# Transformer block with convolution branch, top-k attention, cross-attention and feed-forward

A Trainium2 kernel in Tile, and a series of changes to it. Each change is traced through the code, then its result is given.

The kernel issues its work in code order under `tc.manual_schedule()`, and semaphores are generated from the tracked reads and writes of each tile. Weight chunks are streamed in the order of `STREAM`; for all but `conv` 0, ScalarE copies them into a high part, VectorE subtracts to get a low part, and TensorE sums three products of high and low parts into PSUM banks. Side work runs as generators in `chains`, which `tick` advances by one step per call, and many convolution taps wait in `fill` until the priced VectorE time falls behind the priced TensorE time. Pools with a fixed number of slots per tag hold the tiles: 6 for `highs` and `lows`, 2 for `w4`, 12 for `t8`, and 2, 4 and 2 PSUM banks for `mm`, `acc` and `aux`. The tile `picked` holds the key-selection scores, the two additive masks in `bias` and the index keys `ki2`.

## The inputs

The reference program's inputs, by name, type and shape:

~~~text
x: float32 [1, 256, 1024]
mem: float32 [1, 256, 1024]
norm_mix_g: float32 [1, 1024]
w_in: float32 [1, 1024, 7752]
b_gate: float32 [1, 2048]
conv_w: float32 [1, 31, 1024]
conv_b: float32 [1, 1024]
conv_ln_g: float32 [1, 1024]
conv_ln_b: float32 [1, 1024]
w_conv_out: float32 [1, 1024, 1024]
w_attn_out: float32 [1, 1024, 1024]
w_mix_out: float32 [1, 1024, 1024]
norm_x_g: float32 [1, 1024]
norm_mem_g: float32 [1, 1024]
wx_q: float32 [1, 1024, 512]
wx_kv: float32 [1, 1024, 1024]
wx_o: float32 [1, 512, 1024]
norm_ffn_g: float32 [1, 1024]
w_ff1: float32 [1, 1024, 4096]
w_ff2: float32 [1, 4096, 1024]
norm_final_g: float32 [1024]
~~~

## The kernel

This version passes the check below. Parts that the changes do not touch are left out, as marked.

~~~python
from contextlib import ExitStack
import concourse.bass as bass
import concourse.tile as tile
from concourse import mybir
from concourse.masks import make_identity
from concourse._compat import with_exitstack
F32 = mybir.dt.float32
F32R = mybir.dt.float32r
BF16 = mybir.dt.bfloat16
AF = mybir.ActivationFunctionType
ALU = mybir.AluOpType
AX = mybir.AxisListType
PSUM = bass.MemoryType.PSUM
P = 128
D = 1024
S = 256
KT = D // P
EPS = 1e-6
TAPS = 31
NH = 8
HD = 128
XH = 4
K_TOP = 64
FREE = K_TOP
IDX_SCALE = float((8 ** -0.5) * (64 ** -0.5))
ATT_SCALE = float(HD ** -0.5)
NEG_FILL = -1.0e38
NEG_TAKEN = -3.4e38
NEG_BIAS = -1.0e30
STREAM = (
    [("conv", i) for i in range(4)]
    + [("qi", i) for i in range(2)]
    + [("ki", 0)]
    + [("conv", i) for i in range(4, 8)]
    + [("gc", i) for i in range(4)]
    + [("ga", i) for i in range(4)]
# ... lines 37 to 49 left out
INDEX = {c: n for n, c in enumerate(c for c in STREAM if c[0] != "ki")}
NK = 72
N_CHUNK = KT * S
HALVES = 6
EARLY = (3,)
QUADS = 12
BY_DMA = 3
PACE = 5
WHOLE = (("conv", 0),)
SEVEN = tuple(range(1, 14))
JOINED = 14
WIDE = (0, *range(4, 13))
ADDED = (4, 6, 8, 10, 11, 12, 13)
ALL_ADDED = 13
FIRST = STREAM.index(("f1", 2))
BY_HALVES = ()
class Counted:
    def __init__(self, engine, price):
        self.engine, self.price, self.total = engine, price, 0.0
    def __getattr__(self, name):
        fn = getattr(self.engine, name)
        def call(*args, **kwargs):
            out = kwargs["out"] if "out" in kwargs else args[0]
            n = 1
            for d in out.shape[1:]:
                n *= d
            self.total += self.price(n, args, kwargs)
            return fn(*args, **kwargs)
        return call
class Parts:
    def __init__(self, tiles):
        self.tiles = tiles
    def of(self, part, kt, n):
        t = self.tiles[kt // 4][:, kt % 4 : kt % 4 + n, part, :]
        return t[:, 0, :] if n == 1 else t
    def behind(self, kt, row):
        return self.tiles[kt // 4][:, kt % 4, :, row:]
    def high(self, kt, n=1):
        return self.of(0, kt, n)
    def low(self, kt, n=1):
        return self.of(1, kt, n)
    def both(self, kt):
        return self.tiles[kt // 4][:, kt % 4, :, :].rearrange("p a n -> p (a n)")
def pe_price(n, args, kwargs):
    return n / 2.4 * (1 if args[1].dtype == F32R else 4)
def dve_price(n, args, kwargs):
    pointer = any(isinstance(a, bass.AP) and a.shape[-1] == 1 for a in list(args[2:]) + list(kwargs.values()))
    return n / 0.96 + (125 if pointer else 70)
@with_exitstack
def block_kernel(ctx, tc, x, xt, mem, memt, wst, wki, vecs, convw, gout, out):
    nc = tc.nc
    ctx.enter_context(tc.manual_schedule())
    pe = Counted(nc.tensor, pe_price)
    dve = Counted(nc.vector, dve_price)
    act = nc.scalar.activation
    cst = ctx.enter_context(tc.tile_pool(name="cst", bufs=1))
    big = ctx.enter_context(tc.tile_pool(name="big", bufs=1))
    raws = ctx.enter_context(tc.tile_pool(name="raws", bufs=3))
    highs = ctx.enter_context(tc.tile_pool(name="highs", bufs=HALVES))
    lows = ctx.enter_context(tc.tile_pool(name="lows", bufs=HALVES))
    work = ctx.enter_context(tc.tile_pool(name="work", bufs=2))
    small = ctx.enter_context(tc.tile_pool(name="small", bufs=4))
    psum = ctx.enter_context(tc.tile_pool(name="psum", bufs=2, space=PSUM))
    def t8(name, dt=F32, shape=(P, KT, S)):
        return big.tile(list(shape), dt, tag="t8", bufs=12, name=name)
    def parts_t8(name, nkt=KT):
        return Parts([t8(f"{name}{c}", F32R, (P, 4, 2, S)) for c in range(nkt // 4)])
    def w2(name, dt=F32, shape=(P, 512)):
        return work.tile(list(shape), dt, tag="w2", bufs=8, name=name)
    def w4(name, dt=F32, shape=(P, KT, P)):
        return work.tile(list(shape), dt, tag="w4", bufs=2, name=name)
    def bank(tag, bufs, name):
        return psum.tile([P, 512], F32, tag=tag, bufs=bufs, name=name)
    def ps_mm(name):
        return bank("mm", 2, name)
    def ps_acc(name):
        return bank("acc", 4, name)
    def ps_aux(name):
        return bank("aux", 2, name)
    mm_turn = [1]
    def ps_turn(name):
        mm_turn[0] += 1
        return (ps_mm if mm_turn[0] % 2 else ps_acc)(name)
    prepared, whole, elsewhere = {}, {}, set()
    order = [c for c, key in enumerate(STREAM) if key[0] != "f1" or key[1] < 3]
    early = set(EARLY)
    raw_of, landed, sums_of = {}, set(), {}
# ... lines 137 to 147 left out
    def load(parts=1):
# ... lines 149 to 152 left out
        fetch(c, t8(f"raw{c}", F32, (P, N_CHUNK)) if c in early else raws.tile([P, N_CHUNK], F32, tag="raw", name=f"raw{c}"),
# ... lines 154 to 168 left out
        elif c == FIRST:
            high_jobs.extend(last_jobs())
    def release(key, c, q, last):
        if key[0] == "f1" and key[1] > 1:
            i = 4 if key[1] == 2 else key[1] + 1
            if key[1] != 3 and i < 16:
                fetch(STREAM.index(("f1", i)), raw_of[FIRST], 2, q)
        elif last and c not in early:
            load()
# ... lines 178 to 187 left out
        def of(kind, i):
            return jobs_of(STREAM.index((kind, i)))
# ... lines 190 to 197 left out
    class Stage:
        def __init__(self, key, high, steps=(), slot=True, needs=None):
            self.key, self.high, self.steps, self.slot, self.needs = key, high, list(steps), slot, needs
            if not slot:
                elsewhere.add(key)
        def here(self):
            return self.needs in landed
        def step(self):
            self.steps.pop(0)()
    def seven(key, c):
        def b():
            return raw_of[c].rearrange("p (k h n) -> p k h n", k=2, h=2)
        def flat():
            return raw_of[c].rearrange("p (j n) -> p j n", j=4)
# ... lines 212 to 219 left out
        def inner(j):
            t = sums[0]
            if key[1] != ALL_ADDED:
                dve.tensor_tensor(out=t[:, j, :], in0=t[:, j - 1, :], in1=flat()[:, 2 * j - 4, :], op=ALU.add)
            if j == 3:
                release(key, c, 1, True)
        def stage(name, src_of, n, steps=()):
            def high():
                src = src_of()
                if steps:
                    both = t8(f"{name}{c}", F32R, (P, 2, 2, 512))
                    hi, lo = both[:, 0], both[:, 1]
                else:
                    hi = highs.tile([P, N_CHUNK // 2], F32R, tag="hi", name=f"hi{c}{name}")
                    lo = lows.tile([P, N_CHUNK // 2], F32R, tag="lo", name=f"lo{c}{name}")
                    hi, lo = (w[:, : n * 512].rearrange("p (j n) -> p j n", j=n) for w in (hi, lo))
                act(hi, src, AF.Copy)
                def low():
                    dve.tensor_tensor(out=lo, in0=src, in1=hi.bitcast(F32), op=ALU.subtract)
                    prepared[(*key, name)] = (hi, lo)
                low_jobs.append(low)
            return Stage((*key, name), high, steps, not steps, (key, 0))
        return [stage("left", lambda: b()[:, :, 0, :], 2), stage("last", lambda: flat()[:, 3:4, :], 1),
                stage("outer", lambda: sums[0][:, 0:2, :], 2, (outer,)),
                stage("inner", lambda: sums[0][:, 2:4, :], 2, (lambda: inner(2), lambda: inner(3)))]
    def high(key, c, ns, q, last):
        raw, n = raw_of[c], ns.stop - ns.start
        if (*key, q) in elsewhere:
            both = t8(f"both{c}_{q}", F32R, (P, 2, n))
            hi, lo = both[:, 0, :], both[:, 1, :]
        else:
            hi = highs.tile([P, N_CHUNK // 2], F32R, tag="hi", name=f"hi{c}_{q}")[:, :n]
            lo = lows.tile([P, N_CHUNK // 2], F32R, tag="lo", name=f"lo{c}_{q}")[:, :n]
        act(hi, raw[:, ns], AF.Copy)
        def low():
            dve.tensor_tensor(out=lo, in0=raw[:, ns], in1=hi.bitcast(F32), op=ALU.subtract)
            prepared[(*key, q)] = (hi, lo)
            release(key, c, q, last)
        low_jobs.append(low)
    def split_high():
        if high_jobs and high_jobs[0].here() and (not high_jobs[0].slot or nsplit[0] - nused[0] < HALVES - held[0]):
            job = high_jobs.pop(0)
            nsplit[0] += job.slot
            while job.steps:
                job.step()
            job.high()
    def split_low():
        if low_jobs:
            low_jobs.pop(0)()
        for job in high_jobs[:3]:
            if job.steps and job.here():
                job.step()
                break
    nsplit, nused, held = [0], [0], [1]
    def weights(kind, i, half, kt):
        key = (kind, i, half)
        while key not in prepared:
            split_high()
            split_low()
        nused[0] += key not in elsewhere
        return [w if kt is None else w.rearrange("p (k n) -> p k n", k=kt) for w in prepared.pop(key)]
    chains, fours, fill, turn, done, ended = [], [], [], [0], [], []
    added = [(1, 5000)] * 5 + [(2, 5000)] * 2 + [(2, 2500), (3, 3000)] * 5 + [(3, 5000)] * 8
    shifts = [*range(20, 13, -1), *(s for s in range(13, 8, -1) for _ in range(2)), *range(8, 0, -1)]
    add_next, ready, held_back = [0.0], {}, []
    def add_some():
        if added and added[0][0] in ready and pe.total >= add_next[0]:
            pair, pause = added.pop(0)
            add_next[0] = pe.total + pause
            ready[pair]()
            if pair not in [p for p, _ in added]:
                held_back.append((pe.total + 10000, pair))
        if held_back and pe.total >= held_back[0][0]:
            fill.extend(queues.pop(held_back.pop(0)[1]))
    def split_ahead():
        split_low()
        split_high()
    def tick():
        for c in list(chains):
            if next(c, "end") == "end":
                chains.remove(c)
        while (len(fill) > 1 or (fill and (len(ended) > 5 or nused[0] < 5))) and dve.total < pe.total - (1000 if len(done) < 4 else 0):
            fill_one()
        if fours and next(fours[0], "end") == "end":
            fours.clear()
        dve.total = max(dve.total, pe.total - 2000)
        add_some()
    def fill_one():
        some = [q for q in fill[:3] if q is not turn[0]] or fill
        q = some[0] if len(some[0]) < 10 and len(fill) > 3 else max(some, key=len)
        turn[0] = q
        q.pop(0)()
        if not q:
            fill.remove(q)
    def finish(chain):
        while chain in chains:
            tick()
    def start(gen):
        chains.append(gen)
        return gen
    def split(hi, lo, src):
        act(hi, src, AF.Copy)
        dve.tensor_tensor(out=lo, in0=src, in1=hi.bitcast(F32), op=ALU.subtract)
    def mm3(ps, ah, al, bh, bl, start, stop):
        pe.matmul(ps, ah, bh, start=start, stop=False)
        pe.matmul(ps, ah, bl, start=False, stop=False)
        pe.matmul(ps, al, bh, start=False, stop=stop)
    def mm_b(ps, wh, wl, x2, kt, start, stop):
        mm3(ps, wh, wl, x2.high(kt), x2.low(kt), start, stop)
    def tile_b(ps, w, x2, kts=range(KT), wide=False, late=False, back=False):
        ps = ps[: w[0].shape[2]]
        def lows(last):
            for kt in kts:
                pe.matmul(ps[:, S:], w[1][:, kt, :], x2.high(kt), start=False, stop=last and kt == KT - 1)
        if wide and not late:
            for kt in kts:
                pe.matmul(ps, w[0][:, kt, :], x2.both(kt), start=kt == 0, stop=back and kt == KT - 1)
                if back and kt == 0:
                    lows(False)
            if not back:
                lows(True)
            return
        for kt in kts:
            wh, wl = w[0][:, kt, :], w[1][:, kt, :]
            if not wide:
                mm_b(ps[:, :S], wh, wl, x2, kt, kt == 0, kt == KT - 1)
            elif kt == 0:
                pe.matmul(ps, wh, x2.both(kt), start=True, stop=False)
                pe.matmul(ps[:, S:], wl, x2.high(kt), start=False, stop=False)
            else:
                pe.matmul(ps[:, S:], wl, x2.high(kt), start=False, stop=False)
                pe.matmul(ps, wh, x2.both(kt), start=False, stop=kt == KT - 1)
    back = [False]
    def is_wide(kind, ct):
        return kind in ("f1", "qi", "gc", "ga", "ao", "xk", "q", "k") or (kind in ("mix", "co") and ct < 6)
    def tile_behind(ps, w, x2, row, back=False):
        both = ps.rearrange("p (a n) -> p a n", a=2)
        def lows(last):
            for kt in range(KT):
                pe.matmul(both[:, 1, row:], w[1][:, kt, :], x2.high(kt)[:, row:], start=False, stop=last and kt == KT - 1)
        for kt in range(KT):
            lo = row
            pe.matmul(both[:, :, lo:], w[0][:, kt, :], x2.behind(kt, lo), start=kt == 0, stop=back and kt == KT - 1)
            if back and kt == 0:
                lows(False)
        if not back:
            lows(True)
    def form_b(kind, i, x2, after, ps_of=ps_mm):
        for ct in range(2):
            w = weights(kind, i, ct, KT)
            if (kind, i, ct) != ("mix", 3, 1):
                split_ahead()
            ps = ps_of(f"ps_{kind}{i}{ct}")
            wide = is_wide(kind, 2 * i + ct)
            tile_b(ps, w, x2, wide=wide, back=back[0])
            back[0] = wide and not back[0]
            after(2 * i + ct, ps if wide else ps[:, :S])
            tick()
    def form_b_late(kind, i, x2, after, cuts=(KT - 1,), ps_of=None):
        ws, banks = [], []
        held[0] = 2
        for ct in range(2):
            ws.append(weights(kind, i, ct, KT))
            split_ahead()
            banks.append((ps_of or ps_mm)(f"ps_{kind}{i}{ct}"))
            tile_b(banks[ct], ws[ct], x2, range(cuts[0]), is_wide(kind, 2 * i + ct), True)
        for lo, hi in zip(cuts, (*cuts[1:], KT)):
            for ct in range(2):
                tile_b(banks[ct], ws[ct], x2, range(lo, hi), is_wide(kind, 2 * i + ct), True)
        for ct in range(2):
            after(2 * i + ct, banks[ct] if is_wide(kind, 2 * i + ct) else banks[ct][:, :S])
            tick()
        held[0] = 1
    def merge(dst, ps):
        act(dst, ps[:, S:], AF.Copy)
        yield
        dve.tensor_tensor(out=dst, in0=ps[:, :S], in1=dst, op=ALU.add)
    def merge_now(dst, ps):
        for _ in merge(dst, ps):
            pass
    def copy_out(dst, ps, now=False):
        if ps.shape[1] == S:
            act(dst, ps, AF.Copy)
        elif now:
            merge_now(dst, ps)
        else:
            start(merge(dst, ps))
    def copy_to(dst):
        return lambda ct, ps: copy_out(dst[:, ct, :], ps)
    g_first = cst.tile([P, KT], F32, name="g_first")
    nc.scalar.dma_start(g_first, vecs[:, 5 * KT : 6 * KT])
# ... lines 411 to 413 left out
    vec = cst.tile([P, 72], F32, name="vec")
    nc.gpsimd.dma_start(vec, vecs)
    bgc, bga, cvb, lng, lnb, g_mix, g_mem, g_x, g_ffn = (vec[:, 8 * j : 8 * j + 8] for j in range(9))
    cw = cst.tile([P, KT, TAPS], F32, name="cw")
# ... lines 418 to 421 left out
    zero = w2("zero")
    nc.vector.memset(zero, 0.0)
    zero_r = w4("zero_r", F32R, (P, 512))
    nc.vector.tensor_copy(zero_r, zero)
    ident = cst.tile([P, P], F32, name="ident")
    make_identity(nc, ident)
    half = cst.tile([P, 2], F32, name="half")
    nc.gpsimd.memset(half, -0.5)
    onesd = cst.tile([P, P], F32, name="onesd")
    nc.gpsimd.memset(onesd, 1.0 / D)
    table = cst.tile([P, 1], F32, name="table")
    nc.gpsimd.memset(table, 0.0)
    picked = w4("picked", F32, (P, D))
    ki2 = picked[:, 3 * S :]
    nc.vector.memset(picked[:FREE, :P], 0.0)
    nc.scalar.activation(half, half, AF.Sigmoid, bias=0.0, scale=0.0)
    nc.gpsimd.memset(half, -0.5)
    ps = ps_aux("ps_warm")
    for j in range(5):
        nc.tensor.matmul(ps, zero_r[:, :P], zero_r, start=True, stop=True)
    def power(ms, name):
        rs = small.tile([P, 2], F32, tag="rs", name=f"rs_{name}")
        nc.gpsimd.tensor_tensor(out=rs, in0=ms, in1=half, op=ALU.pow)
        return rs
    def row_square(src, rb, ss):
        junk = w2(f"junk_{src.name if hasattr(src, 'name') else ''}{rb}", BF16, (P, D))
        act(junk, src[:, rb, :], AF.Square, accum_out=ss[:, rb : rb + 1])
    def rsqrt(sums, name):
        ps = ps_aux(f"ps_{name}")
        for rb in range(2):
            pe.matmul(ps[:, 2 * rb : 2 * rb + 2], sums[:, rb * P : rb * P + P], onesd[:, :2], start=True, stop=True)
        ms = small.tile([P, 2], F32, tag="ms", name=f"ms_{name}")
        dve.tensor_scalar(ms, ps[:, :4].rearrange("p (r t) -> p r t", r=2)[:, :, 0], EPS, None, ALU.add)
        return power(ms, name)
    def spread(cols, name):
        ps = ps_aux(f"ps_{name}")
        for rb in range(2):
            pe.transpose(ps[:, rb * P : rb * P + P], cols[:, rb : rb + 1].to_broadcast([P, P]), ident)
        return ps[:, :S]
    n2 = parts_t8("n_p")
    n_f = t8("n_f")
    ss = small.tile([P, 2], F32, tag="ss", name="ss_n")
    ptn = [ps_acc(f"pt_n{c}") for c in range(4)]
    xg = t8("xg")
    ss2 = small.tile([P, 2], F32, tag="ss2", name="ss2_n")
# ... lines 467 to 475 left out
    dve.tensor_tensor_reduce(out=n_f[:, 0:2, :].rearrange("p k s -> p (k s)"), in0=x_rm[:, 1, D // 2 :],
                             in1=x_rm[:, 1, D // 2 :], scale=1.0 / D, scalar=EPS, op0=ALU.mult, op1=ALU.add,
                             accum_out=ss2[:, 1:2])
    dve.tensor_tensor(out=ss, in0=ss, in1=ss2, op=ALU.add)
    rs_n = power(ss, "n")
    for kt in range(KT):
        src = ptn[kt // 2][:, (kt % 2) * S : (kt % 2) * S + S]
        if kt in (4, 6):
            dve.tensor_scalar(xg[:, kt, :], src, g_first[:, kt : kt + 1], None, ALU.mult)
        else:
            act(xg[:, kt, :], src, AF.Copy, scale=g_first[:, kt : kt + 1])
    first = whole["conv", 0]
    ps_first = ps_mm("ps_conv00")
    def first_products(kts):
        for kt in kts:
            pe.matmul(ps_first[:, :S], first[:, kt, :], xg[:, kt, :], start=kt == 0, stop=kt == KT - 1)
    first_products(range(2))
    rsb_n = spread(rs_n, "rsb_n")
    rsb = w2("rsb", F32, (P, S))
    for lo, hi in ((0, 1), (1, 2), (2, 4), (4, 6), (6, 8)):
        dve.tensor_tensor(out=n_f[:, lo:hi, :], in0=xg[:, lo:hi, :],
                          in1=rsb_n.unsqueeze(1).to_broadcast([P, hi - lo, S]), op=ALU.mult)
    for c in range(0, KT, 2):
        split(n2.high(c, 2), n2.low(c, 2), n_f[:, c : c + 2, :])
        if c == 2:
            act(rsb, rsb_n, AF.Copy)
    split_high()
    split_high()
    pe.total = dve.total = 0.0
    mem2 = parts_t8("mem_p")
    rs_m = cst.tile([P, 2], F32, name="rs_m")
    mrb = cst.tile([P, S], F32, name="mrb")
    def memory():
        mem_rm = t8("mem_rm", F32, (P, 2, D))
        mem_t = t8("mem_t")
        nc.sync.dma_start(mem_rm, mem.rearrange("(r p) d -> p r d", p=P))
        nc.sync.dma_start(mem_t, memt)
        yield
        yield
        yield
        ss = small.tile([P, 2], F32, tag="ss", name="ss_m")
        for rb in range(2):
            row_square(mem_rm, rb, ss)
            yield
        dve.tensor_scalar(ss, ss, 1.0 / D, EPS, ALU.mult, ALU.add)
        nc.gpsimd.tensor_tensor(out=rs_m, in0=ss, in1=half, op=ALU.pow)
        yield
        for kt in range(KT + 1):
            if kt < KT:
                act(mem2.high(kt), mem_t[:, kt, :], AF.Copy, scale=g_mem[:, kt : kt + 1])
            if kt > 0:
                j = kt - 1
                dve.scalar_tensor_tensor(out=mem2.low(j), in0=mem_t[:, j, :], scalar=g_mem[:, j : j + 1],
                                         in1=mem2.high(j).bitcast(F32), op0=ALU.mult, op1=ALU.subtract)
            yield
        act(mrb, spread(rs_m, "mrb"), AF.Copy)
    u = t8("u")
    acc = t8("acc")
    usum = cst.tile([P, S], F32, tag="sums", bufs=2, name="usum")
    def tap(t, s):
        def go():
            j = TAPS - 1 - s
            if s == 0:
                act(acc[:, t, :], u[:, t, :], AF.Identity, scale=cw[:, t, j : j + 1], bias=cvb[:, t : t + 1])
            else:
                dve.scalar_tensor_tensor(out=acc[:, t, s:], in0=u[:, t, : S - s], scalar=cw[:, t, j : j + 1],
                                         in1=acc[:, t, s:], op0=ALU.mult, op1=ALU.add)
        return go
    def settled(t):
        done.append(t)
        if len(done) == KT:
            norms.append(start(layer_norm()))
        if len(done) > 1:
            dve.tensor_tensor(out=usum, in0=usum if len(done) > 2 else acc[:, done[0], :],
                              in1=acc[:, t, :], op=ALU.add)
    def last_tap(t):
        def go():
            ended.append(t)
            if t // 4 not in by_four:
                settled(t)
        return go
    by_four = {1: range(31 - QUADS, 31)}
    def four_tiles(g):
        ts, taps = slice(4 * g, 4 * g + 4), by_four[g]
        sums = w4(f"four{g}", F32, (P, 4, S))
        ring = t8(f"ring{g}", F32, (P, 2, 4, S))
        for n, s in enumerate(taps):
            dst = ring[:, n % 2, :, s:] if n else sums[:, :, s:]
            for t in range(4):
                act(dst[:, t, :], u[:, 4 * g + t, : S - s], AF.Copy, scale=cw[:, 4 * g + t, TAPS - 1 - s : TAPS - s])
                if (4 * n + t) % PACE != PACE - 1:
                    yield
            if 0 < n < QUADS - BY_DMA:
                dve.tensor_tensor(out=sums[:, :, s:], in0=sums[:, :, s:], in1=dst, op=ALU.add)
            elif n:
                nc.gpsimd.dma_start(sums[:, :, s:], dst, accum_op=ALU.add)
        s = taps[0]
        for _ in range(4 if BY_DMA else 1):
            yield
        while added or held_back:
            yield
        dve.tensor_tensor(out=acc[:, ts, s:], in0=acc[:, ts, s:], in1=sums[:, :, s:], op=ALU.add)
        del by_four[g]
        for t in ended:
            if t // 4 == g:
                settled(t)
# ... lines 582 to 595 left out
    def conv_tile(i, half):
        key = ("conv", i)
        w = weights("conv", i, half, KT) if key not in WHOLE else None
        split_ahead()
        if (i, half) == (0, 0):
            first_products(range(2, KT))
            return ps_first
        ps = (ps_turn if i > 0 else ps_mm)(f"ps_conv{i}{half}")
        if w:
            tile_b(ps, w, n2, wide=i > 0, back=back[0])
            back[0] = i > 0 and not back[0]
        else:
            for kt in range(KT):
                pe.matmul(ps[:, :S], whole[key][:, half * KT + kt, :], xg[:, kt, :], start=kt == 0, stop=kt == KT - 1)
        return ps
    def conv_in(i):
# ... lines 612 to 615 left out
        else:
            dve.tensor_tensor(out=sg, in0=psg[:, :S], in1=rsb, op=ALU.mult)
        act(sg, sg, AF.Sigmoid)
        tick()
        psa = conv_tile(i, 1)
        if i:
            merge_now(u[:, i, :], psa)
        else:
            dve.tensor_tensor(out=sg, in0=sg, in1=rsb, op=ALU.mult)
        dve.tensor_tensor(out=u[:, i, :], in0=u[:, i, :] if i else psa[:, :S], in1=sg, op=ALU.mult)
        tick()
        tap(i, 0)()
        queue = [tap(i, s) for s in range(1, TAPS) if s not in (*delays.get(i // 2, ()), *by_four.get(i // 4, ()))]
        queue.append(last_tap(i))
        if i // 2 not in delays:
            fill.append(queue)
        else:
            queues.setdefault(i // 2, []).append(queue)
            if i % 2:
                delay = iter(delays[i // 2])
                ready[i // 2] = lambda: add_tap(i // 2, next(delay))
        if ("conv", i) in WHOLE:
            split_low()
            load()
    for i in range(4):
        conv_in(i)
        if i == 1:
            start(memory())
    qi_t = t8("qi_t", F32, (P, 4, S))
    def query_part(dst, ps):
        both = ps.rearrange("p (a n) -> p a n", a=2)[:, :, FREE:]
        act(dst, both[:, 1, :], AF.Copy)
        yield
        dve.tensor_tensor(out=dst, in0=both[:, 0, :], in1=dst, op=ALU.add)
    for ct in range(4):
        w = weights("qi", ct // 2, ct % 2, KT)
        split_low()
        if ct < 3:
            split_high()
        ps = ps_turn(f"ps_qi{ct}")
        tile_behind(ps, w, n2, FREE, ct % 2 == 1)
        start(query_part(qi_t[:, ct, FREE:], ps))
        if ct == 2:
            dve.memset(qi_t[:, :, :FREE], 0.0)
        tick()
    assert not back[0]
    wk = weights("ki", 0, 0, KT)
    split_ahead()
    ps = ps_mm("ps_ki")
    tile_b(ps, wk, n2)
    for j in range(2):
        act(ki2[j * 64 : j * 64 + 64, :], ps[:64, :S], AF.Copy)
    wi_t = w2("wi_t", F32, (P, S))
    act(wi_t[64:NK, :], ps[64:NK, :S], AF.Copy, scale=IDX_SCALE)
    tick()
    wi = cst.tile([P, 2, 8], F32, name="wi")
    bias = [picked[:, :P], picked[:, P : 3 * P]]
    def causal(t, qb, value):
        tail = t[:, qb * P :]
        nc.gpsimd.affine_select(out=tail, in_=tail, pattern=[[-1, P]], compare_op=ALU.is_ge, fill=value,
                                base=0, channel_multiplier=1)
    def choose(qb, score):
        def turn(r):
            def go():
                m8 = small.tile([P, 8], F32, tag="m8", name=f"m8_{qb}_{r}")
                dve.max(out=m8, in_=score)
                dve.match_replace(out=score, in_to_replace=m8, in_values=score, imm_value=NEG_TAKEN)
                dve.total += 250
            return go
        def mask():
            rows = slice(0 if qb else FREE, P)
            dve.tensor_scalar(bias[qb][rows], score[rows], -3.3e38, NEG_BIAS, ALU.is_gt, ALU.mult)
            causal(bias[qb], qb, NEG_BIAS)
        return [turn(r) for r in range(K_TOP // 8)] + [mask]
    def index_scores():
        ps = ps_aux("ps_wi")
        for rb in range(2):
            pe.transpose(ps[:, rb * 8 : rb * 8 + 8], wi_t[64:NK, rb * P : rb * P + P], ident[64:NK, 64:NK])
        dve.tensor_copy(wi, ps[:, :16].rearrange("p (r h) -> p r h", r=2))
        for qb in range(2):
            nk = P * (qb + 1)
            score = picked[:, (3 + qb) * P : (3 + qb) * P + nk]
            per = 512 // nk
            for g in range(4 // per):
                banks = [ps_acc(f"ps_idx{qb}{g}{j}").rearrange("p (a n) -> p a n", a=per) for j in range(2)]
                for a in range(per):
                    for j in range(2):
                        rows = slice(64 * j, 64 * j + 64)
                        pe.matmul(banks[j][:, a, :], qi_t[rows, per * g + a, qb * P : qb * P + P], ki2[rows, :nk],
                                  start=True, stop=True)
                for j in range(2):
                    rl = w2(f"rl{qb}{g}{j}", F32, (P, per, nk))
                    act(rl, banks[j], AF.Relu)
                    yield
                    for a in range(per):
                        h = 2 * (per * g + a) + j
                        if h == 0:
                            dve.tensor_scalar(score, rl[:, a, :], wi[:, qb, 0:1], None, ALU.mult)
                        else:
                            dve.scalar_tensor_tensor(out=score, in0=rl[:, a, :], scalar=wi[:, qb, h : h + 1], in1=score,
                                                     op0=ALU.mult, op1=ALU.add)
            causal(score, qb, NEG_FILL)
            yield
            fill.insert(0, choose(qb, score))
    start(index_scores())
    for i in range(4, 8):
# ... lines 722 to 724 left out
    def gate(t, ps, b):
        src = ps
        if ps.shape[1] > S:
            yield from merge(t, ps)
            yield
            src = t
        act(t, src, AF.Sigmoid, bias=b)
    for kind, dst, b in (("gc", gc_t, bgc), ("ga", ga_t, bga)):
        for i in range(4):
            form_b(kind, i, n2, lambda ct, ps: start(gate(dst[:, ct, :], ps, b[:, ct : ct + 1])), ps_turn)
    def form_a(kind, hf, x2, dst, scale):
        accs = [ps_acc(f"ps_{kind}{hf}{rb}") for rb in range(2)]
        for q in range(4):
# ... lines 738 to 789 left out
    def parts_of(kt):
        hi, src = u2[0].high(kt, 2), acc[:, kt : kt + 2, :]
        dve.tensor_tensor(out=u2[0].low(kt, 2), in0=src, in1=hi.bitcast(F32), op=ALU.subtract)
    o2 = parts_t8("o_p")
    parts = (slice(0, P), slice(P, 3 * P))
    def head(h, q, k):
# ... lines 796 to 802 left out
        mx = small.tile([P, 2], F32, tag="mx", name=f"mx{h}")
        sm = small.tile([P, 2], F32, tag="sm", name=f"sm{h}")
# ... lines 805 to 835 left out
    def qk(name):
        return big.tile([P, 2, S], F32, tag="qk", bufs=4, name=name)
# ... lines 838 to 840 left out
        def after_k(ct, ps):
            copy_out(k[:, ct % 2, :], ps)
            heads.append(start(head(ct, q[:, ct % 2, :], k[:, ct % 2, :])))
# ... lines 844 to 852 left out
    def gate_branch(ct, ps):
        t = ps
        if ps.shape[1] > S:
            t = w2(f"ya{ct}", F32, (P, S))
            yield from merge(t, ps)
        dve.tensor_tensor(out=ga_t[:, ct, :], in0=t, in1=ga_t[:, ct, :], op=ALU.mult)
# ... lines 859 to 885 left out
    class Squares:
        def __init__(self, name, late=KT - 2):
            self.late, self.late_parts = late, []
            self.name, self.due, self.sums = name, [], w2(f"sums_{name}", F32, (P, 2, S))
# ... lines 890 to 901 left out
        def add(self):
            if self.due:
                self.due.pop()()
        def fold(self, last):
            self.add()
            if last:
                dve.tensor_tensor(out=self.sums, in0=self.sums, in1=self.last, op=ALU.add)
            dve.tensor_tensor(out=self.sums[:, 0, :], in0=self.sums[:, 0, :], in1=self.sums[:, 1, :], op=ALU.add)
        def by_row(self, ps, parts, exponent=-0.5):
# ... lines 911 to 914 left out
            ms = small.tile([P, 2], F32, tag="ms", name=f"ms_{self.name}")
# ... lines 916 to 920 left out
            return ms
    def residual(x2, g):
        def go(ct, ps):
            if ct == 3:
# ... lines 925 to 948 left out
    sc = small.tile([P, 2], F32, tag="sc", name="sc")
    nsc = small.tile([P, 2], F32, tag="nsc", name="nsc")
    ox2 = parts_t8("ox_p", XH)
    qx = t8("qx", F32, (P, XH, S))
    def cross_rstd():
# ... lines 954 to 957 left out
        ms = small.tile([P, 2], F32, tag="ms", name="ms_cx")
        dve.tensor_scalar(ms, ps[:, :4].rearrange("p (r t) -> p r t", r=2)[:, :, 0], EPS, None, ALU.add)
        return power(ms, "cx")
    def cross_scales(rs):
        dve.tensor_scalar(nsc, rs, -ATT_SCALE, None, ALU.mult)
        dve.tensor_scalar(sc, rs, ATT_SCALE, None, ALU.mult)
    class Head:
        def __init__(self, h):
            self.h = h
        def scores(self, ps_of):
            h = self.h
            self.ps = ps_of(f"ps_xs{h}").rearrange("p (r n) -> p r n", r=2)
            for rb in range(2):
                pe.matmul(self.ps[:, rb, :], qx[:, h, rb * P : rb * P + P], kx[:, h, :], start=True, stop=True)
        def largest(self):
            self.mx = small.tile([P, 2], F32, tag="mx", name=f"xmx{self.h}")
            dve.tensor_reduce(out=self.mx, in_=self.ps, axis=AX.X, op=ALU.max)
        def exps(self):
            h, mx = self.h, self.mx
            dve.tensor_tensor(out=mx, in0=mx, in1=nsc, op=ALU.mult)
            self.sm = small.tile([P, 2], F32, tag="sm", name=f"xsm{h}")
# ... lines 979 to 982 left out
        def scaled(self):
            dve.reciprocal(self.sm, self.sm)
            for rb in range(2):
                dve.tensor_scalar(self.p[:, rb, :], self.p[:, rb, :], self.sm[:, rb : rb + 1], None, ALU.mult)
# ... lines 987 to 993 left out
        def values(self):
            h = self.h
            po = ps_aux(f"ps_xo{h}")
            for kb in range(2):
                pe.matmul(po[:, :S], vx[:, kb, h * HD : h * HD + HD], self.ptr[:, kb, :], start=kb == 0, stop=kb == 1)
            split(ox2.high(h), ox2.low(h), po[:, :S])
    hs = [Head(h) for h in range(XH)]
    def after_xq(ct, ps):
        act(qx[:, ct, :], ps, AF.Copy)
    def query(ct, w=None, kts=range(KT), ps=None):
        if w is None:
            w = weights("xq", 1, ct % 2, KT)
            ps = ps_mm(f"ps_xq1{ct % 2}")
        tile_b(ps, w, c2, kts)
        if kts.stop == KT:
            after_xq(ct, ps[:, :S])
        return w, ps
    banks_of = {}
    def open_banks(name):
        banks = [ps_acc(f"ps_{name}{c}") for c in range(4)]
        banks_of.update({ct: banks[ct // 2].rearrange("p (j n) -> p j n", j=2) for ct in range(KT)})
        return [banks[ct // 2][:, (ct % 2) * S : (ct % 2) * S + S] for ct in range(KT)]
    def cross_out(w, k, cts):
        for ct in cts:
            cs = slice(ct * P, ct * P + P)
            mm_b(dst[ct], w[0][:, 0, cs], w[1][:, 0, cs], ox2, k, k == 0 and ct % 2 == 0, False)
# ... lines 1020 to 1064 left out
    split_ahead()
    def form_c_last(kind, i, dst, x2, ks, after):
        w = [weights(kind, i, k, 1) for k in range(2)]
        held[0] = 2
# ... lines 1069 to 1079 left out
    def turn_pair(ct):
        dve.transpose(turned[:, ct * S : ct * S + 2 * S], h_t[:, ct : ct + 2, :].rearrange("p k s -> p (k s)"))
# ... lines 1082 to 1089 left out
        def low():
            for t in (ct, ct + 1):
                dve.scalar_tensor_tensor(out=f2.low(t), in0=h_t[:, t, :], scalar=g_ffn[:, t : t + 1],
                                         in1=f2.high(t).bitcast(F32), op0=ALU.mult, op1=ALU.subtract)
# ... lines 1094 to 1124 left out
    def relu(ps, t):
        if ps.shape[1] == S:
            act(t, ps, AF.Relu)
        else:
            yield from merge(t, ps)
            yield
            act(t, t, AF.Relu)
    def part(c, t, js, sh, sl):
        act(sh[:, js, :], t, AF.Copy)
        yield
        dve.tensor_tensor(out=sl[:, js, :], in0=t, in1=sh[:, js, :].bitcast(F32), op=ALU.subtract)
# ... lines 1136 to 1145 left out
    def activation(c, ct, ps, t, sh, sl):
        if c in (0, 15):
            yield from by_halves(c, ct, ps, t, sh, sl)
            return
        wide = c > 2 and ps.shape[1] > S
        if wide:
            act(t.rearrange("p (a j) n -> p a j n", a=2)[:, :, 2 * ct : 2 * ct + 2, :],
                ps.rearrange("p (a r n) -> p a r n", a=2, r=2), AF.Copy)
        else:
            yield from relu(ps, t[:, 2 * ct : 2 * ct + 2, :].rearrange("p r n -> p (r n)"))
        if ct == 0:
            return
        if wide:
            yield
            dve.tensor_tensor(out=t[:, 0:4, :], in0=t[:, 0:4, :], in1=t[:, 4:8, :], op=ALU.add)
            yield
            act(t[:, 0:4, :], t[:, 0:4, :], AF.Relu)
        act(t[:, 0:4, :], t[:, 0:4, :], AF.Square)
        yield
        js = slice(0, 4)
        if c in SEVEN:
            dve.tensor_tensor(out=t[:, 4:6, :], in0=t[:, 0:1, :].to_broadcast([P, 2, P]), in1=t[:, 1:3, :], op=ALU.subtract)
            yield
            dve.tensor_tensor(out=t[:, 6, :], in0=t[:, 1, :], in1=t[:, 5, :], op=ALU.subtract)
            yield
            dve.tensor_tensor(out=t[:, 7, :], in0=t[:, 3, :], in1=t[:, 6, :], op=ALU.subtract)
            yield
            js = slice(1, 8)
        elif c < JOINED:
            dve.tensor_tensor(out=t[:, 4:6, :], in0=t[:, 1:4:2, :], in1=t[:, 0:4:2, :], op=ALU.subtract)
            yield
            js = slice(0, 6)
        yield from part(c, t[:, js, :], slice(0, js.stop - js.start), sh, sl)
    class Hidden:
        def __init__(self, c):
            self.c, self.jobs = c, []
            parts = t8(f"fs{c}", F32R, (P, 2, 7, P))
            self.hi, self.lo = parts[:, 0], parts[:, 1]
            self.t = t8(f"ft{c}", F32, (P, KT, P)) if c == 2 else w4(f"ft{c}")
        def after(self, ct, ps):
            self.jobs.append(start(activation(self.c, ct % 2, ps, self.t, self.hi, self.lo)))
        def of(self, j):
            return self.hi[:, j, :], self.lo[:, j, :]
        def row(self, k, rb):
            return self.of(2 * k + 1 - rb)
        def done(self):
            for job in self.jobs:
                finish(job)
# ... lines 1194 to 1200 left out
    banks, used = {}, {}
    def product(name, a, w, j, cs=slice(0, 512)):
        if name not in banks:
            banks[name] = {"2": ps_acc, "3": ps_acc, "4": ps_acc, "5": ps_acc, "7": ps_mm}.get(name, ps_aux)(f"ps_p{name}")
        used[name] = used.get(name, 0) + 1
        open_on = name in "234"
        mm3(banks[name], *a, w[0][:, j, cs], w[1][:, j, cs], used[name] == 1, used[name] == uses[name] and not open_on)
# ... lines 1208 to 1222 left out
    TERMS = {"left": (("1", 0), ("2", 2)), "last": (("3", 6),), "outer": (("5", 4), ("7", 3)), "inner": (("6", 5), ("4", 1))}
    def seventh(x, name):
        w = weights("f2", x.c, name, None)
        split_ahead()
        for j, (bank_name, part) in enumerate(TERMS[name]):
            product(bank_name, x.of(part), w, j)
# ... lines 1229 to 1237 left out
    ss = small.tile([P, 2, 3], F32, tag="sso", name="ss_o")
    rs = small.tile([P, 2], F32, tag="rso", name="rs_o")
    def by_tiles(ap):
        return ap.rearrange("p (k f) -> p k f", f=P)
    def last_residual(rb, ps, lo, hi):
        h = h_rm[:, lo // P : hi // P, 1 - rb, :]
        ps = by_tiles(ps)
        dve.scalar_tensor_tensor(out=h, in0=ps, scalar=r2[0][:, 1 - rb : 2 - rb], in1=h, op0=ALU.mult, op1=ALU.add)
    def g_of(lo, hi):
        return by_tiles(g_out[lo // 512][:, lo % 512 : lo % 512 + hi - lo])
# ... lines 1248 to 1275 left out
    def add_to(rb, lo, hi, ps, scales):
        h = h_rm[:, lo // P : hi // P, 1 - rb, :]
        dve.scalar_tensor_tensor(out=h, in0=by_tiles(ps), scalar=scales[:, 1 - rb : 2 - rb], in1=h, op0=ALU.mult, op1=ALU.add)
# ... lines 1279 to 1293 left out
    minus = small.tile([P, 2], F32, tag="minus", name="minus")
# ... lines 1295 to 1309 left out
    for c in range(JOINED, 16):
# ... lines 1311 to 1313 left out
        hidden[c].done()
    def last_products(rb, hf, ps, cs=slice(0, 512), fresh=False):
        cols = slice(hf * 512 + cs.start, hf * 512 + cs.stop)
        for (c, k), w in ws.items():
            mm3(ps, *hidden[c].row(k, rb), w[0][:, 0, cols], w[1][:, 0, cols], fresh and c == JOINED and k == 0,
                c == 15 and k == 1)
# ... lines 1320 to 1350 left out
    def cols(m, i):
        return m[:, i * 256 : i * 256 + 256].reshape(KT, P, 2, P).transpose(2, 0, 1, 3).reshape(2 * KT, P, P)
    def quarter(m, i, nkt):
        hf, kq = divmod(i, nkt // 4)
        return m[kq * 512 : kq * 512 + 512, hf * 512 : hf * 512 + 512].reshape(4, P, 512)
# ... lines 1356 to 1375 left out
def kernel(**inputs):
# ... lines 1377 to 1382 left out
    def cols(v):
        return v.reshape(-1, P).T
    def feature_major(m):
        return np.ascontiguousarray(m.reshape(S, KT, P).transpose(2, 1, 0))
# ... lines 1387 to 1393 left out
    args = [nc.dram_tensor(f"in_{n}_dram", a.shape, mybir.dt.from_np(a.dtype), kind="ExternalInput").ap()
            for n, a in arrays.items()]
    args.append(nc.dram_tensor("out_0_dram", (2, P, D), F32, kind="ExternalOutput").ap())
# ... lines 1397 to 1402 left out
~~~

## The check

Each version is built for the chip and then run in the instruction-level simulator with its race detector on. The run must end, and the outputs must be finite and agree with the reference within bounds. A version can fail by a data race (a PSUM bank conflict among them), a semaphore race, a deadlock, NaN or inf, wrong values, a read of memory that it has not written, or a refusal by the build. The simulator fills memory that was never written with NaN and refuses most reads of bytes that still belong to an earlier tile. Tile gives a tile its slot at its first write; tiles of one tag take their slots in the order in which the code first writes them, while other ready work may be reordered; a deadlock over slots is found when the kernel is built.

## Change 1, to the kernel above

~~~diff
--- before.py
+++ after.py
@@ -433,7 +433,6 @@
     nc.gpsimd.memset(table, 0.0)
     picked = w4("picked", F32, (P, D))
     ki2 = picked[:, 3 * S :]
-    nc.vector.memset(picked[:FREE, :P], 0.0)
     nc.scalar.activation(half, half, AF.Sigmoid, bias=0.0, scale=0.0)
     nc.gpsimd.memset(half, -0.5)
     ps = ps_aux("ps_warm")
@@ -520,6 +519,7 @@
         dve.tensor_scalar(ss, ss, 1.0 / D, EPS, ALU.mult, ALU.add)
         nc.gpsimd.tensor_tensor(out=rs_m, in0=ss, in1=half, op=ALU.pow)
         yield
+        act(mrb, spread(rs_m, "mrb"), AF.Copy)
         for kt in range(KT + 1):
             if kt < KT:
                 act(mem2.high(kt), mem_t[:, kt, :], AF.Copy, scale=g_mem[:, kt : kt + 1])
~~~

The change removes the memset of `picked[:FREE, :P]` and has `memory()` also compute `mrb` through `spread` right after `rs_m`, keeping the later write. Two things are to be checked: whether every row of `bias[0]` is written before `causal` and the attention heads read it, and whether the added `ps_mrb` bank fits the order in which the two `aux` slots are taken and released.

`bias[0]` is `picked[:, :P]`, 128 rows by 128 columns. The rest of `picked` is `bias[1]` in columns 128 to 383, the scores in 384 to 767 and `ki2` from 768, so none of their writers reaches columns 0 to 127. For `qb` 0, `mask` sets `rows = slice(0 if qb else FREE, P)`, and VectorE writes rows 64 to 127 only. Then `causal(bias[qb], qb, NEG_BIAS)` takes `tail = t[:, qb * P :]` with `in_=tail`, which is all 128 rows.

GpSimd therefore reads 64 rows by 128 columns that no instruction wrote once the memset is gone. No wait can supply a missing producer. A chip would be harmed as well: where the column is at most the row, `affine_select` keeps the input, so stale bytes would enter the mask.

In `memory()`, the GpSimd `pow` into `rs_m` precedes `spread`, whose two transposes fill `ps_mrb`. Its only reader is the ScalarE copy into `mrb`, and the printed readers of `rsb_n` were issued earlier. The `aux` order holds; the version fails on `picked`.

Verdict: it reads memory that it has not written, or goes out of bounds.

Result: the version read memory that it had not written, or went out of bounds.

~~~text
RuntimeError: Attempt to read data for sbuf tensor picked_115 (id: 20) accessed memory that's partially uninitialized
~~~

## Change 2, to the kernel above

~~~diff
--- before.py
+++ after.py
@@ -642,23 +642,8 @@
         if i == 1:
             start(memory())
     qi_t = t8("qi_t", F32, (P, 4, S))
-    def query_part(dst, ps):
-        both = ps.rearrange("p (a n) -> p a n", a=2)[:, :, FREE:]
-        act(dst, both[:, 1, :], AF.Copy)
-        yield
-        dve.tensor_tensor(out=dst, in0=both[:, 0, :], in1=dst, op=ALU.add)
-    for ct in range(4):
-        w = weights("qi", ct // 2, ct % 2, KT)
-        split_low()
-        if ct < 3:
-            split_high()
-        ps = ps_turn(f"ps_qi{ct}")
-        tile_behind(ps, w, n2, FREE, ct % 2 == 1)
-        start(query_part(qi_t[:, ct, FREE:], ps))
-        if ct == 2:
-            dve.memset(qi_t[:, :, :FREE], 0.0)
-        tick()
-    assert not back[0]
+    for i in range(2):
+        form_b("qi", i, n2, copy_to(qi_t), ps_turn)
     wk = weights("ki", 0, 0, KT)
     split_ahead()
     ps = ps_mm("ps_ki")
~~~

The change computes the `qi` projection over all rows with `form_b` and `copy_to(qi_t)`, dropping the `tile_behind` loop, the zero fill of `qi_t` and the assertion. Two things are to be checked: whether every column of `qi_t` has its `merge` completed in code order before `index_scores` reads it, and whether the added `split_high` on the last tile leaves the `highs` and `lows` slots in a workable order.

`is_wide` includes `"qi"`, so `copy_out` gets 512 columns and starts `merge` on the 256 columns of `qi_t[:, ct, :]`. The tick in the same pass runs its ScalarE copy, and the next tick its VectorE add. For tile 3 that next tick is the one after `act(wi_t[64:NK, :], ...)`, while `start(index_scores())` comes later. All four adds thus precede the score matmuls, and columns 0 to 63, zeroed before, now hold projections.

Rows 0 to 63 of `bias[0]` still get their zeros from the memset. `assert not back[0]` stood after a loop that never wrote `back`, so it enters False; four toggles return it to False.

`split_high` takes a slotted job only while `nsplit[0] - nused[0] < HALVES - held[0]`, that is below 5. Half n, counted from 0, then has n at most `nused[0]` + 4, and its slot was held by half n - 6, at most `nused[0]` - 2. The half just handed out is `nused[0]` - 1, so the older one's products are already issued. `lows` also has 6 slots and is written later, in the same order; every release lies behind.

Verdict: it passes the check.

Result: the version passed the check.

## Change 3, on top of change 2

This one passes the check and is taken as given; later changes start from it.

~~~diff
--- before.py
+++ after.py
@@ -281,7 +281,7 @@
     chains, fours, fill, turn, done, ended = [], [], [], [0], [], []
     added = [(1, 5000)] * 5 + [(2, 5000)] * 2 + [(2, 2500), (3, 3000)] * 5 + [(3, 5000)] * 8
     shifts = [*range(20, 13, -1), *(s for s in range(13, 8, -1) for _ in range(2)), *range(8, 0, -1)]
-    add_next, ready, held_back = [0.0], {}, []
+    add_next, ready, held_back = [33000.0], {}, []
     def add_some():
         if added and added[0][0] in ready and pe.total >= add_next[0]:
             pair, pause = added.pop(0)
@@ -298,7 +298,7 @@
         for c in list(chains):
             if next(c, "end") == "end":
                 chains.remove(c)
-        while (len(fill) > 1 or (fill and (len(ended) > 5 or nused[0] < 5))) and dve.total < pe.total - (1000 if len(done) < 4 else 0):
+        while (len(fill) > 1 or (fill and (len(ended) > 5 or nused[0] < 5))) and dve.total < pe.total - 1000:
             fill_one()
         if fours and next(fours[0], "end") == "end":
             fours.clear()
@@ -520,6 +520,7 @@
         dve.tensor_scalar(ss, ss, 1.0 / D, EPS, ALU.mult, ALU.add)
         nc.gpsimd.tensor_tensor(out=rs_m, in0=ss, in1=half, op=ALU.pow)
         yield
+        act(mrb, spread(rs_m, "mrb"), AF.Copy)
         for kt in range(KT + 1):
             if kt < KT:
                 act(mem2.high(kt), mem_t[:, kt, :], AF.Copy, scale=g_mem[:, kt : kt + 1])
@@ -668,8 +669,7 @@
                 dve.total += 250
             return go
         def mask():
-            rows = slice(0 if qb else FREE, P)
-            dve.tensor_scalar(bias[qb][rows], score[rows], -3.3e38, NEG_BIAS, ALU.is_gt, ALU.mult)
+            dve.tensor_scalar(bias[qb], score, -3.3e38, NEG_BIAS, ALU.is_gt, ALU.mult)
             causal(bias[qb], qb, NEG_BIAS)
         return [turn(r) for r in range(K_TOP // 8)] + [mask]
     def index_scores():
~~~

## Change 4, on top of change 3

~~~diff
--- before.py
+++ after.py
@@ -21,7 +21,6 @@
 HD = 128
 XH = 4
 K_TOP = 64
-FREE = K_TOP
 IDX_SCALE = float((8 ** -0.5) * (64 ** -0.5))
 ATT_SCALE = float(HD ** -0.5)
 NEG_FILL = -1.0e38
@@ -82,8 +81,6 @@
     def of(self, part, kt, n):
         t = self.tiles[kt // 4][:, kt % 4 : kt % 4 + n, part, :]
         return t[:, 0, :] if n == 1 else t
-    def behind(self, kt, row):
-        return self.tiles[kt // 4][:, kt % 4, :, row:]
     def high(self, kt, n=1):
         return self.of(0, kt, n)
     def low(self, kt, n=1):
@@ -281,7 +278,7 @@
     chains, fours, fill, turn, done, ended = [], [], [], [0], [], []
     added = [(1, 5000)] * 5 + [(2, 5000)] * 2 + [(2, 2500), (3, 3000)] * 5 + [(3, 5000)] * 8
     shifts = [*range(20, 13, -1), *(s for s in range(13, 8, -1) for _ in range(2)), *range(8, 0, -1)]
-    add_next, ready, held_back = [33000.0], {}, []
+    add_next, ready, held_back = [0.0], {}, []
     def add_some():
         if added and added[0][0] in ready and pe.total >= add_next[0]:
             pair, pause = added.pop(0)
@@ -352,18 +349,6 @@
     back = [False]
     def is_wide(kind, ct):
         return kind in ("f1", "qi", "gc", "ga", "ao", "xk", "q", "k") or (kind in ("mix", "co") and ct < 6)
-    def tile_behind(ps, w, x2, row, back=False):
-        both = ps.rearrange("p (a n) -> p a n", a=2)
-        def lows(last):
-            for kt in range(KT):
-                pe.matmul(both[:, 1, row:], w[1][:, kt, :], x2.high(kt)[:, row:], start=False, stop=last and kt == KT - 1)
-        for kt in range(KT):
-            lo = row
-            pe.matmul(both[:, :, lo:], w[0][:, kt, :], x2.behind(kt, lo), start=kt == 0, stop=back and kt == KT - 1)
-            if back and kt == 0:
-                lows(False)
-        if not back:
-            lows(True)
     def form_b(kind, i, x2, after, ps_of=ps_mm):
         for ct in range(2):
             w = weights(kind, i, ct, KT)
@@ -433,7 +418,6 @@
     nc.gpsimd.memset(table, 0.0)
     picked = w4("picked", F32, (P, D))
     ki2 = picked[:, 3 * S :]
-    nc.vector.memset(picked[:FREE, :P], 0.0)
     nc.scalar.activation(half, half, AF.Sigmoid, bias=0.0, scale=0.0)
     nc.gpsimd.memset(half, -0.5)
     ps = ps_aux("ps_warm")
@@ -529,7 +513,6 @@
                 dve.scalar_tensor_tensor(out=mem2.low(j), in0=mem_t[:, j, :], scalar=g_mem[:, j : j + 1],
                                          in1=mem2.high(j).bitcast(F32), op0=ALU.mult, op1=ALU.subtract)
             yield
-        act(mrb, spread(rs_m, "mrb"), AF.Copy)
     u = t8("u")
     acc = t8("acc")
     usum = cst.tile([P, S], F32, tag="sums", bufs=2, name="usum")
~~~

The change deletes `FREE`, `behind`, `tile_behind`, the `picked` memset and the later `mrb` write, and resets `add_next` to 0.0. Two things are to be checked: whether every part of `picked` that is read has been written, with its first write still in workable `w4` order, and whether the single early `mrb` write follows the final `rs_m` and precedes every reader.

`picked` has five parts. `ki2` gets two copies of 64 rows by 256 columns, each score gets a full `tensor_scalar` at `h == 0`, and `mask` in the version it starts from writes all 128 rows of `bias[qb]` before `causal` reads them. Row p below 64 has p + 1 causal keys, at most 64, and eight turns of 8 take them all; `mask` itself gives the zeros there. The memset had no remaining reader.

The first write is now the copy into `ki2`. Of the printed `w4` tiles `zero_r` still comes first, and `four1` later, since it reads `u` tiles 4 to 7, made after `ki`. Two slots serve that order.

`rs_m` has one printed writer, the GpSimd `pow`, issued before `spread`. The deleted line copied the same values again. The kernel above passes with that late write alone, so its readers stand after that point and the early write precedes them. `add_next` at 0.0, its value in the kernel above, only lets `add_some` act sooner, still gated by `added[0][0] in ready`. The deleted names have no printed use left.

Verdict: it passes the check.

Result: the version passed the check.
